# A change to a kernel

A Trainium2 kernel in Tile for eight cores. Each change is traced through the code before it is run; then its result is given, and at the end why.

## The inputs

From the reference program:

~~~python
D_MODEL = 1024
BATCH = 1
SEQ = 2048
DEPTH = 1
DEC_BATCH = 1
DEC_SEQ = 512
PAST_LEN = 128
N_META = 16
EPS = 1e-6
CONV_WIDTH = 3 * D_MODEL // 8
CONV_HEADS = 6
POOL_GROUPS = 4
POOL_WINDOWS = (2, 4, 8, 16)
POOL_WIDTH = 3 * D_MODEL // 8
POOL_GROUP_DIM = POOL_WIDTH // POOL_GROUPS
FOURIER_HEADS = 4
FOURIER_WIDTH = D_MODEL - CONV_WIDTH - POOL_WIDTH
FOURIER_HEAD_DIM = FOURIER_WIDTH // FOURIER_HEADS
MIX_WIDTH = CONV_WIDTH + POOL_WIDTH + FOURIER_WIDTH
IN_WIDTH = 3 * CONV_WIDTH + POOL_WIDTH + FOURIER_WIDTH
D_FF = -(-8 * D_MODEL // (3 * 256)) * 256
kernel_name = "hymba_conv_pool_fourier_encoder"
_drawn_inputs = setup_float32
def setup_float32(seed: int = 0) -> dict:
    key = jax.random.key(0)
    ks = jax.random.split(key, 16)
    f32 = jnp.float32
    nrm = lambda k, shape, s: jax.random.normal(k, shape, f32) * s
    return {
        "x_prompt": nrm(ks[0], (BATCH, SEQ, D_MODEL), 1.0),
        "x_sample": nrm(ks[1], (DEC_BATCH, DEC_SEQ, D_MODEL), 1.0),
        "meta_tokens": nrm(ks[2], (N_META, D_MODEL), 1.0),
        "norm1_g": 1.0 + nrm(ks[3], (DEPTH, D_MODEL), 0.02),
        "w_in": nrm(ks[4], (DEPTH, D_MODEL, IN_WIDTH), D_MODEL ** -0.5),
        "conv_w": nrm(ks[5], (DEPTH, 3, CONV_WIDTH), 3 ** -0.5),
        "pool_w": nrm(ks[6], (DEPTH, POOL_GROUPS, POOL_GROUP_DIM, POOL_GROUP_DIM), POOL_GROUP_DIM ** -0.5),
        "pool_scale": 1.0 + nrm(ks[7], (DEPTH, POOL_WIDTH), 0.1),
        "mix_g": 1.0 + nrm(ks[8], (DEPTH, MIX_WIDTH), 0.02),
        "w_out": nrm(ks[9], (DEPTH, MIX_WIDTH, D_MODEL), MIX_WIDTH ** -0.5),
        "norm2_g": 1.0 + nrm(ks[10], (DEPTH, D_MODEL), 0.02),
        "w_gate_up": nrm(ks[11], (DEPTH, D_MODEL, 2 * D_FF), D_MODEL ** -0.5),
        "w_down": nrm(ks[12], (DEPTH, D_FF, D_MODEL), D_FF ** -0.5),
        "final_g": 1.0 + nrm(ks[13], (D_MODEL,), 0.02),
    }
def setup_float32(seed=0):
    import zlib
    import numpy as np
    out = dict(_drawn_inputs(seed))
    spreads = {}
    factors = {'norm1_g': 2.941, 'mix_g': 3.879, 'norm2_g': 5.215, 'final_g': 2.739}
    for name, (base, spread) in spreads.items():
        noise = np.random.default_rng([zlib.crc32(name.encode()), seed]).standard_normal(out[name].shape)
        drawn = base * np.exp(spread * noise) if base else spread * noise
        out[name] = __import__('jax').numpy.asarray(drawn.astype(out[name].dtype))
    for name, factor in factors.items():
        out[name] = (out[name] * factor).astype(out[name].dtype)
    return out
def setup_inputs():
    return {k: jnp.asarray(v).astype(jnp.bfloat16) for k, v in setup_float32(0).items()}
~~~

## The kernel

This version passes the check below. Lines that stand in the diff are not repeated here, as marked.

~~~python
from contextlib import ExitStack
import ml_dtypes
import numpy as np
import concourse.bass as bass
from concourse import mybir
BF = mybir.dt.bfloat16
F32 = mybir.dt.float32
ACTF = mybir.ActivationFunctionType
ALU = mybir.AluOpType
D = 1024
LP, LS = 2064, 528
NP_, NS = 129, 33
NT = 2 * (NP_ + NS)
NG = NP_ + NS
EPS = 1e-6
NDFF = 2816
NF = NDFF // 128
# ... lines 18 to 24 stand in the diff
            j = i if r else i + 23
            if j < 128:
                a[i, j] = 1
        rev = np.zeros((128, 128))
        for i in range(128):
# ... lines 30 to 36 stand in the diff
            if 0 <= j <= 15:
                p2a[16 + q, 16 + j] = 1
        for q in range(48):
            i = q if r else q + 23
            if i < 48:
                p2b[32 + q, i] = 1
                if 8 <= i < 40:
                    p2c[32 + q, i - 8] = 1
            j = 47 - q if r else 54 - q
            if 0 <= j <= 47:
                p2b[80 + q, 48 + j] = 1
                if 7 <= j < 39:
                    p2c[80 + q, 32 + j - 7] = 1
        p3d = np.zeros((128, 96))
        p3a = np.zeros((128, 23))
        for i in range(31):
            p3d[i, 64 + i] = 1
        if r == 0:
            for m in range(16):
# ... lines 56 to 64 stand in the diff
    t0 = np.zeros((8, 128, NT), np.float64)
    for r in range(8):
        k = NP_ * r + 1 + np.arange(NP_)
        ks = NS * r + 1 + np.arange(NS)
        def cs(n, kk, length):
            ang = 2 * np.pi * ((n[:, None] * kk[None, :]) % length) / length
            return np.cos(ang) / np.sqrt(length), np.sin(ang) / np.sqrt(length)
        for s in range(8):
            n = NP_ * s + 1 + np.arange(128)
            c, q = cs(n, k, LP)
            tm[r, :, s, :NP_], tm[r, :, s, NP_:] = c, q
            n = NS * s + 1 + np.arange(32)
            n = np.concatenate([n, LS - n])
            c, q = cs(n, ks, LS)
            ts[r, :, s, :NS], ts[r, :, s, NS:] = c, q
        t0[r, :64, NP_:NG] = ts[r, :, 0, :NS]
        t0[r, :64, NG + NP_:] = ts[r, :, 0, NS:]
        n = np.array([NP_ * (i + 1) for i in range(15)] + [0])
        rows = 64 + np.array(list(range(15)) + [30])
        c, q = cs(n, k, LP)
        t0[r, rows, :NP_], t0[r, rows, NG:NG + NP_] = c, q
        n = np.array([NS * (i + 1) for i in range(15)] + [0])
        rows = 64 + np.array(list(range(15, 30)) + [30])
        c, q = cs(n, ks, LS)
        t0[r, rows, NP_:NG], t0[r, rows, NG + NP_:] = c, q
    b = ml_dtypes.bfloat16
    return tm.astype(b), ts.astype(b), t0.astype(b)
def _head_tables():
    a = np.arange(64)
    ang = 2 * np.pi * ((a[:, None] * a[None, :]) % 64) / 64
    out = np.zeros((128, 3, 128))
    for h in range(2):
        s = slice(64 * h, 64 * h + 64)
        out[s, 0, s] = np.cos(ang) / 8
# ... lines 99 to 123 stand in the diff
    groups = [list(range(8))]
    x, xs = ins["x_prompt"][0], ins["x_sample"][0]
    meta = ins["meta_tokens"]
# ... lines 127 to 149 stand in the diff
        psp = top.enter_context(tc.psum_pool(name="psp", bufs=8))
        def ps_tile():
            return psp.tile([128, 512], F32, name="ps")
        early = ExitStack()
# ... lines 154 to 199 stand in the diff
            sync.dma_start(out=wout[:, :, 512 * h:512 * h + 512], in_=wo_src[:, :, 512 * h:512 * h + 512])
        gu_src = w_gu.rearrange("(k p) c -> p k c", p=128)
        gut = []
        def load_gu(i):
            t = gup.tile([128, 8, 512], BF, name="gu")
            sync.dma_start(out=t[:, :, 0:256], in_=gu_src[:, :, 256 * i:256 * i + 256])
            sync.dma_start(out=t[:, :, 256:512], in_=gu_src[:, :, NDFF + 256 * i:NDFF + 256 * i + 256])
# ... lines 207 to 243 stand in the diff
        xo = per.tile([128, 8, NT], BF, name="xo")
        def outview(t, c0=0):
            return (t[:, c0:c0 + NT].rearrange("p (g c) -> p g c", g=2)[:, :, 0:NP_],
                    t[:, c0:c0 + NT].rearrange("p (g c) -> p g c", g=2)[:, :, NP_:NG])
        def inview(t):
            m = t[:, 2:288].rearrange("p (g c) -> p g c", g=2)[:, :, 6:6 + NP_]
            s = t[:, 290:384].rearrange("p (g c) -> p g c", g=2)[:, :, 6:6 + NS]
            return m, s
        for k in range(8):
# ... lines 253 to 329 stand in the diff
            return m, s
# ... lines 331 to 470 stand in the diff
            o = 128 * (f % 2)
            pg, pu = ps_tile(), ps_tile()
            for k in range(8):
# ... lines 474 to 479 stand in the diff
            act.activation(sg[:], gs[:], ACTF.Silu)
# ... lines 481 to 486 stand in the diff
            sq3 = late.tile([128, 8, 128], BF, name=f"sq3_{ci}")
            for j in range(8):
                ps = ps_tile()
                for f in range(NF):
                    pe.matmul(ps[:, 0:n], wdn[:, f, 128 * j:128 * j + 128], actT[:, f, c0:c1], start=(f == 0), stop=(f == NF - 1))
                h3f = wk.tile([128, 128], F32, name="h3f")
                for s0, s1, rev in SEGS[ci]:
                    o = h3f[:, s0:s1]
                    if rev:
                        o = o[:, ::-1]
                    dve.tensor_tensor(o, ps[:, s0:s1], h2[:, j, c0 + s0:c0 + s1], op=ALU.add)
                act.activation(sq3[:, j, :n], h3f[:, :n], ACTF.Square)
                dve.tensor_scalar(h3[:, j, :n], h3f[:, :n], gfin[:, j:j + 1], None, op0=ALU.mult)
            rp = ps_tile()
# ... lines 501 to 508 stand in the diff
                pe.matmul(tp[j // 4][0:n, 128 * (j % 4):128 * (j % 4) + 128], h3[:, j, :n], idt[:], start=True, stop=True)
            act.activation(ob[0:n, 0:512], tp[0][0:n, :], ACTF.Copy, scale=rr[0:n])
            dve.tensor_scalar(ob[0:n, 512:1024], tp[1][0:n, :], rr[0:n], None, op0=ALU.mult)
            orec = late.tile([128, 8, D], BF, name=f"orec_{ci}")
            with tc.collective(replica_groups=groups, shared_outs=[orec[0:n]], sems=1) as cc:
                (sem,) = cc.sems
                inc = cc.remote_dma_broadcast_einops(orec[0:n], ob[0:n, :], remote_sem=sem, repeat="R p f -> S p R f")
                cc.wait_inc(sem, inc, acquire=[orec[0:n]])
            emit_out(nc, outs, orec, ci)
def emit_out(nc, outs, orec, ci):
    o0, o1 = outs[0][0], outs[1][0]
    q = (nc.sync, nc.scalar)
    for r in range(8):
        e = q[r % 2]
        if ci == 0:
            lo = NP_ * r + 1 - 16
            s = max(0, -lo)
            e.dma_start(out=o0[lo + s:lo + 128, :], in_=orec[s:128, r, :])
        elif ci == 1:
            t = NP_ * r + 129 - 16
            e.dma_start(out=o0[t:t + 1, :], in_=orec[0:1, r, :])
            lo = NS * r + 1 - 16
            s = max(0, -lo)
            e.dma_start(out=o1[lo + s:lo + NS, :], in_=orec[1 + s:1 + NS, r, :])
            hi = LP - NP_ * r - 1 - 16
            e.dma_start(out=o0[hi - 93:hi + 1, :], in_=orec[34:128, r, :][:, :])
        else:
            hi = LP - NP_ * r - 95 - 16
            m = 35 if r < 7 else 34
            e.dma_start(out=o0[hi - m + 1:hi + 1, :], in_=orec[35 - m:35, r, :])
            hi = LS - NS * r - 1 - 16
            m = 33 if r < 7 else 32
            e.dma_start(out=o1[hi - m + 1:hi + 1, :], in_=orec[35 + 33 - m:68, r, :])
~~~

## The check

Each version is built for the chip and then run in the instruction-level simulator with its race detector on. The run must end, and the outputs must be finite and agree with the reference within bounds. A version can fail by a data race, a semaphore race, a deadlock, NaN or inf, wrong values, a read of memory that it has not written, or a refusal by the build. The simulator fills memory that was never written with NaN and refuses most reads of bytes that still belong to an earlier tile. Tile gives a tile its slot at its first write; tiles of one tag take their slots in the order in which the code first writes them, while other ready work may be reordered; a deadlock over slots is found when the kernel is built.

## Change 1, to the kernel above

~~~diff
--- before.py
+++ after.py
@@ -18,7 +18,7 @@
 def input_shard_spec():
     return {}
 def _perm_tables():
-    out = np.zeros((8, 128, 567), np.float32)
+    out = np.zeros((8, 128, 727), np.float32)
     for r in range(8):
         a = np.zeros((128, 128))
         for i in range(128):
@@ -30,7 +30,7 @@
             rev[i, 127 - i] = 1
         p2a = np.zeros((128, 32))
         p2b = np.zeros((128, 96))
-        p2c = np.zeros((128, 64))
+        p2c = np.zeros((128, 96))
         for q in range(16):
             p2a[q, q] = 1
             j = 15 - q if r else 22 - q
@@ -56,9 +56,9 @@
                 p3a[30 + m, m + 7] = 1
                 if m >= 1:
                     p3d[30 + m, m - 1] = 1
-        out[r] = np.concatenate([a, rev, p2a, p2b, p2c, p3d, p3a], axis=1)
+        out[r] = np.concatenate([a, rev, p2a, p2b, p2c, p3d, p3a, np.eye(128)], axis=1)
     return out.astype(ml_dtypes.bfloat16)
-PA, PJ, P2A, P2B, P2C, P3D, P3A = 0, 128, 256, 288, 384, 448, 544
+PA, PJ, P2A, P2B, P3D, P3A, PI = 0, 128, 256, 288, 480, 576, 599
 def _dft_tables():
     tm = np.zeros((8, 128, 8, 2 * NP_), np.float64)
     ts = np.zeros((8, 64, 8, 2 * NS), np.float64)
@@ -99,25 +99,61 @@
         out[s, 1, s] = np.sin(ang) / 8
         out[s, 2, s] = -np.sin(ang) / 8
     return out.astype(ml_dtypes.bfloat16)
-def _inv_counts():
-    out = np.zeros((8, 128, 3, NT), np.float32)
-    wins = (2, 4, 8, 16)
+BANDS = ((0, 0, NP_), (128, NP_ - 16, 16), (128, NG, NG), (256, NP_, NS), (256, NG + 97, 65))
+NB = sum(w for _, _, w in BANDS)
+def _band_tables():
+    out = np.zeros((8, 128, 4, NB), np.float64)
     for r in range(8):
-        pos = {}
-        for length, w, base in ((LP, NP_, 0), (LS, NS, NP_)):
-            n = w * r + 1 + np.arange(w)
-            pos[base] = (n, length)
-            pos[base + NG] = (length - n, length)
-        for base, (n, length) in pos.items():
-            for g, win in enumerate(wins):
-                left, right = win // 2, win - 1 - win // 2
-                cnt = np.minimum(n + right, length - 1) - np.maximum(n - left, 0) + 1
-                for f in range(96):
-                    row = 96 * g + f
-                    out[r, row % 128, row // 128, base:base + len(n)] = 1.0 / cnt
+        src = {}
+        for c in range(144):
+            src[c] = (0, NP_ * r - 7 + c)
+            src[144 + c] = (1, LP - 1 - NP_ * r - (c - 7))
+        for c in range(48):
+            src[288 + c] = (2, NS * r - 7 + c)
+            src[336 + c] = (3, LS - 1 - NS * r - (c - 7))
+        dst = {}
+        for j in range(NP_):
+            dst[j] = (0, NP_ * r + 1 + j)
+            dst[NG + j] = (1, LP - 1 - NP_ * r - j)
+        for j in range(NS):
+            dst[NP_ + j] = (2, NS * r + 1 + j)
+            dst[NG + NP_ + j] = (3, LS - 1 - NS * r - j)
+        where = {}
+        for c, s in src.items():
+            where[s] = c
+        for g, win in enumerate((2, 4, 8, 16)):
+            left, right = win // 2, win - 1 - win // 2
+            full = np.zeros((384, NT))
+            for o, (seg, n) in dst.items():
+                last = (LP if seg < 2 else LS) - 1
+                lo, hi = max(n - left, 0), min(n + right, last)
+                for m in range(lo, hi + 1):
+                    full[where[(seg, m)], o] = 1.0 / (hi - lo + 1)
+                full[where[(seg, n)], o] -= 1.0
+            c = 0
+            used = np.zeros_like(full)
+            for k0, o0, w in BANDS:
+                out[r, :, g, c:c + w] = full[k0:k0 + 128, o0:o0 + w]
+                used[k0:k0 + 128, o0:o0 + w] = 1
+                c += w
+            assert not (full * (1 - used)).any()
     return out
+def _mixer_tables():
+    tm, ts, t0 = _dft_tables()
+    tsf = np.zeros((8, 128, 8 * 2 * NS), np.float32)
+    tsf[:, :64] = ts.astype(np.float32).reshape(8, 64, -1)
+    hd = np.broadcast_to(_head_tables().astype(np.float32).reshape(1, 128, 384), (8, 128, 384))
+    parts = [tm.astype(np.float32).reshape(8, 128, -1), tsf, t0.astype(np.float32), hd,
+             _band_tables().reshape(8, 128, -1)]
+    return np.concatenate(parts, axis=2).astype(ml_dtypes.bfloat16)
+TS0 = 8 * 2 * NP_
+T00 = TS0 + 8 * 2 * NS
+HD0 = T00 + NT
+BD0 = HD0 + 384
+TABW = BD0 + 4 * NB
 SEGS = (((0, 128, False),), ((0, 34, False), (34, 128, True)), ((0, 35, True), (35, 68, True)))
 CHUNKS = ((0, 128), (128, 256), (256, NT))
+POOL_PIECES = ((0, 0, 0, 96, 0), (1, 1, 0, 32, 96), (2, 1, 32, 64, 0), (3, 2, 0, 64, 64), (4, 2, 64, 32, 0), (5, 3, 0, 96, 32))
 def kernel(tc, ins, outs):
     nc = tc.nc
     sync, gp, dve, act, pe = nc.sync, nc.gpsimd, nc.vector, nc.scalar, nc.tensor
@@ -127,23 +163,7 @@
     w_in, w_out = ins["w_in"][0], ins["w_out"][0]
     w_gu, w_dn = ins["w_gate_up"][0], ins["w_down"][0]
     c_perm = nc.inline_tensor(_perm_tables(), name="c_perm")
-    tm, ts, t0 = _dft_tables()
-    c_tm = nc.inline_tensor(tm, name="c_tm")
-    c_ts = nc.inline_tensor(ts, name="c_ts")
-    c_t0 = nc.inline_tensor(t0, name="c_t0")
-    c_head = nc.inline_tensor(_head_tables(), name="c_head")
-    c_inv = nc.inline_tensor(_inv_counts(), name="c_inv")
-    c_id = nc.inline_tensor(np.eye(128).astype(ml_dtypes.bfloat16), name="c_id")
-    pid = nc.partition_id()
-    first = pid > 0
-    def off(v, lo, hi):
-        return nc.s_assert_within(v, lo, hi, skip_runtime_bounds_check_because="the core index is 0..7, which gives exactly this range")
-    a0 = off(pid * 129 - first * 23, 0, 880)
-    a1 = off(pid * 129 + 105, 105, 1008)
-    b0 = off(1911 - pid * 129, 1008, 1911)
-    b1 = off(2032 + first * 7 - pid * 129, 1136, 2032)
-    sa = off(pid * 33 - first * 23, 0, 208)
-    sb = off(464 + first * 7 - pid * 33, 240, 464)
+    c_tab = nc.inline_tensor(_mixer_tables(), name="c_tab")
     with ExitStack() as top:
         per = top.enter_context(tc.sbuf_pool(name="per", bufs=1))
         gup = top.enter_context(tc.sbuf_pool(name="gup", bufs=5))
@@ -154,46 +174,59 @@
         ea = early.enter_context(tc.sbuf_pool(name="early", bufs=1))
         s1 = ExitStack()
         e1 = s1.enter_context(tc.sbuf_pool(name="e1", bufs=1))
-        perm = e1.tile([128, 567], BF, name="perm")
+        perm = per.tile([128, 727], BF, name="perm")
+        idt = perm[:, PI:PI + 128]
         T = [e1.tile([128, D], BF, name=f"T{i}") for i in range(4)]
-        gains = e1.tile([44, 128], BF, name="gains")
-        idt = per.tile([128, 128], BF, name="idt")
+        g1row = e1.tile([8, 128], BF, name="g1row")
+        gains = e1.tile([36, 128], BF, name="gains")
+        act.dma_start(out=g1row[:], in_=ins["norm1_g"][0].rearrange("(j p) -> j p", p=128))
+        sync.dma_start(out=T[3][0:15, :], in_=x[113:113 + 129 * 14 + 1:129, :])
+        gp.dma_start(out=T[3][30:46, :], in_=meta[:, :])
+        pid = nc.partition_id()
+        first = pid > 0
+        def off(v, lo, hi):
+            return nc.s_assert_within(v, lo, hi, skip_runtime_bounds_check_because="the core index is 0..7, which gives exactly this range")
+        a0 = off(pid * 129 - first * 23, 0, 880)
+        a1 = off(pid * 129 + 105, 105, 1008)
+        b0 = off(1911 - pid * 129, 1008, 1911)
+        b1 = off(2032 + first * 7 - pid * 129, 1136, 2032)
+        sa = off(pid * 33 - first * 23, 0, 208)
+        sb = off(464 + first * 7 - pid * 33, 240, 464)
+        act.dma_start(out=perm[:], in_=c_perm[bass.ds(pid, 1), :, :].rearrange("o p c -> (o p) c"))
         sync.dma_start(out=T[0][:], in_=x[bass.ds(a0, 128), :])
         act.dma_start(out=T[1][:], in_=x[bass.ds(b0, 128), :])
-        gp.dma_start(out=perm[:], in_=c_perm[bass.ds(pid, 1), :, :].rearrange("o p c -> (o p) c"))
         sync.dma_start(out=T[2][0:16, :], in_=x[bass.ds(a1, 16), :])
         act.dma_start(out=T[2][16:32, :], in_=x[bass.ds(b1, 16), :])
         sync.dma_start(out=T[2][32:80, :], in_=xs[bass.ds(sa, 48), :])
         act.dma_start(out=T[2][80:128, :], in_=xs[bass.ds(sb, 48), :])
-        sync.dma_start(out=T[3][0:15, :], in_=x[113:113 + 129 * 14 + 1:129, :])
-        act.dma_start(out=T[3][15:30, :], in_=xs[17:17 + 33 * 14 + 1:33, :])
-        gp.dma_start(out=T[3][30:46, :], in_=meta[:, :])
-        gp.dma_start(out=idt[:], in_=c_id[:, :])
-        for row, n, src in ((0, 8, ins["norm1_g"][0]), (8, 8, ins["mix_g"][0]), (16, 8, ins["norm2_g"][0]),
-                            (24, 8, ins["final_g"]), (32, 3, ins["pool_scale"][0])):
+        gp.dma_start(out=T[3][15:30, :], in_=xs[17:17 + 33 * 14 + 1:33, :])
+        for row, n, src in ((0, 8, ins["mix_g"][0]), (8, 8, ins["norm2_g"][0]),
+                            (16, 8, ins["final_g"]), (24, 3, ins["pool_scale"][0])):
             gp.dma_start(out=gains[row:row + n, :], in_=src.rearrange("(j p) -> j p", p=128))
-        gp.dma_start(out=gains[35:44, :], in_=ins["conv_w"][0].rearrange("t (j p) -> (t j) p", p=128))
-        win = ea.tile([128, 8, 1792], BF, name="win")
+        gp.dma_start(out=gains[27:36, :], in_=ins["conv_w"][0].rearrange("t (j p) -> (t j) p", p=128))
         win_src = w_in.rearrange("(k p) c -> p k c", p=128)
-        for lo, hi in ((1536, 1792), (1152, 1536), (0, 384), (768, 1152), (384, 768)):
-            sync.dma_start(out=win[:, :, lo:hi], in_=win_src[:, :, lo:hi])
-        tmt = ea.tile([128, 8, 2 * NP_], BF, name="tmt")
-        tst = ea.tile([64, 8, 2 * NS], BF, name="tst")
-        t0t = ea.tile([128, NT], BF, name="t0t")
-        head = ea.tile([128, 3, 128], BF, name="head")
-        inv = ea.tile([128, 3, NT], F32, name="inv")
-        gp.dma_start(out=tmt[:], in_=c_tm[bass.ds(pid, 1)].rearrange("o p s c -> (o p) s c"))
-        gp.dma_start(out=tst[:], in_=c_ts[bass.ds(pid, 1)].rearrange("o p s c -> (o p) s c"))
-        gp.dma_start(out=t0t[:], in_=c_t0[bass.ds(pid, 1)].rearrange("o p c -> (o p) c"))
-        gp.dma_start(out=head[:], in_=c_head[:, :, :])
-        gp.dma_start(out=inv[:], in_=c_inv[bass.ds(pid, 1)].rearrange("o p s c -> (o p) s c"))
-        pw = ea.tile([128, 3, 384], BF, name="pw")
-        gp.memset(pw[:], 0.0)
-        pool_w = ins["pool_w"][0]
-        for g, pieces in enumerate((((0, 0, 96, 0),), ((0, 96, 32, 0), (1, 0, 64, 32)),
-                                    ((1, 64, 64, 0), (2, 0, 32, 64)), ((2, 32, 96, 0),))):
-            for kt, p0, n, r0 in pieces:
-                gp.dma_start(out=pw[p0:p0 + n, kt, 96 * g:96 * g + 96], in_=pool_w[g, r0:r0 + n, :])
+        def load_win(name, lo, hi):
+            t = ea.tile([128, 8, hi - lo], BF, name=name)
+            sync.dma_start(out=t[:], in_=win_src[:, :, lo:hi])
+            return t
+        w_f = load_win("w_f", 1536, 1792)
+        w_xa = load_win("w_xa", 0, 384)
+        w_gc = load_win("w_gc", 768, 1152)
+        w_p = load_win("w_p", 1152, 1536)
+        ones = per.tile([128, 128], BF, name="ones")
+        dve.memset(ones[:], 1.0)
+        epst = per.tile([128, 1], F32, name="epst")
+        dve.memset(epst[:], EPS)
+        act.preload_act_table_set("natural_log_exp_and_others")
+        onef = per.tile([1, 1], F32, name="onef")
+        dve.memset(onef[:], 1.0)
+        tab = ea.tile([128, TABW], BF, name="tab")
+        gp.dma_start(out=tab[:], in_=c_tab[bass.ds(pid, 1), :, :].rearrange("o p c -> (o p) c"))
+        pw = ea.tile([96, 6, 128], BF, name="pw")
+        dve.memset(pw[:], 0.0)
+        for q, g, c, n, o in POOL_PIECES:
+            gp.dma_start(out=pw[:, q, o:o + n], in_=ins["pool_w"][0][g, :, c:c + n])
+        w_gb = load_win("w_gb", 384, 768)
         wout = ea.tile([128, 8, D], BF, name="wout")
         wo_src = w_out.rearrange("(k p) c -> p k c", p=128)
         for h in range(2):
@@ -207,37 +240,26 @@
             gut.append(t)
         for i in range(5):
             load_gu(i)
-        ones = per.tile([128, 128], BF, name="ones")
-        dve.memset(ones[:], 1.0)
-        ones3 = ea.tile([128, 384], F32, name="ones3")
-        dve.memset(ones3[:], 1.0)
-        epst = per.tile([128, 1], F32, name="epst")
-        dve.memset(epst[:], EPS)
-        gps = ps_tile()
-        pe.matmul(gps[:, 0:44], gains[0:44, :], idt[0:44, 0:44], start=True, stop=True)
-        gcol = per.tile([128, 44], F32, name="gcol")
-        dve.tensor_copy(gcol[:], gps[:, 0:44])
-        g1, gmix, g2, gfin, pscale, cw = (gcol[:, 0:8], gcol[:, 8:16], gcol[:, 16:24], gcol[:, 24:32],
-                                          gcol[:, 32:35], gcol[:, 35:44])
+        def rstd(out, mean_sq, scale):
+            n = out.shape[0]
+            act.activation(out, mean_sq, ACTF.Ln, bias=epst[0:n], scale=scale)
+            act.activation(out, out, ACTF.Exp, scale=-0.5)
         nrow = (128, 128, 128, 46)
         ms = e1.tile([128, 4], F32, name="ms")
+        dve.memset(ms[:], 0.0)
         junk = e1.tile([128, D], BF, name="junk")
-        for i in range(4):
-            act.activation(junk[:nrow[i], :], T[i][:nrow[i], :], ACTF.Square, accum_out=ms[:nrow[i], i:i + 1])
-        hl = e1.tile([128, 4, 2], BF, name="hl")
-        hlb = e1.tile([128, 4, 2, 128], BF, name="hlb")
-        for i in range(4):
-            n = nrow[i]
-            dve.tensor_copy(hl[:n, i, 0:1], ms[:n, i:i + 1])
-            dve.tensor_tensor(hl[:n, i, 1:2], ms[:n, i:i + 1], hl[:n, i, 0:1], op=ALU.subtract)
-            dve.tensor_copy(hlb[:n, i], hl[:n, i, :].unsqueeze(2).to_broadcast([n, 2, 128]))
+        for i in (3, 0, 1, 2):
+            act.activation(junk[:nrow[i], :], T[i][:nrow[i], :], ACTF.Square, scale=1.0 / 32, accum_out=ms[:nrow[i], i:i + 1])
+        g1ps = ps_tile()
+        pe.matmul(g1ps[:, 0:8], g1row[:], idt[0:8, 0:8], start=True, stop=True)
+        g1 = per.tile([128, 8], F32, name="g1")
+        dve.tensor_copy(g1[:], g1ps[:, 0:8])
         def perm_mm(out_full, lhs_of):
             pe.matmul(out_full[:, 0:128], lhs_of(0, 128), perm[:, PA:PA + 128], start=True, stop=False)
             pe.matmul(out_full[:, 160:288], lhs_of(1, 128), perm[:, PJ:PJ + 128], start=False, stop=False)
             pe.matmul(out_full[:, 128:160], lhs_of(2, 128), perm[:, P2A:P2A + 32], start=False, stop=False)
-            pe.matmul(out_full[:, 288:384], lhs_of(2, 128), perm[:, P2B:P2B + 96], start=False, stop=False)
+            pe.matmul(out_full[:, 288:480], lhs_of(2, 128), perm[:, P2B:P2B + 192], start=False, stop=False)
             pe.matmul(out_full[:, 384:480], lhs_of(3, 46), perm[0:46, P3D:P3D + 96], start=False, stop=False)
-            pe.matmul(out_full[:, 384:448], lhs_of(2, 128), perm[:, P2C:P2C + 64], start=False, stop=False)
             pe.matmul(out_full[:, 0:23], lhs_of(3, 46), perm[0:46, P3A:P3A + 23], start=False, stop=False)
             pe.matmul(out_full[:, 288:311], lhs_of(3, 46), perm[0:46, P3A:P3A + 23], start=False, stop=True)
         xg = ea.tile([128, 8, 480], BF, name="xg")
@@ -253,77 +275,60 @@
             tp = ps_tile()
             perm_mm(tp, lambda i, n: T[i][0:n, 128 * k:128 * k + 128])
             dve.tensor_scalar(xg[:, k, :], tp[:, 0:480], g1[:, k:k + 1], None, op0=ALU.mult)
-            om, os_ = outview(xo[:, k])
-            im, is_ = inview(tp)
-            act.copy(om, im)
-            act.copy(os_, is_)
+            for o, i in zip(outview(xo[:, k]), inview(tp)):
+                act.copy(o, i)
+        hl = e1.tile([128, 4, 2], BF, name="hl")
+        hlb = e1.tile([128, 4, 2, 128], BF, name="hlb")
+        dve.tensor_copy(hl[:, :, 0], ms[:])
+        dve.tensor_tensor(hl[:, :, 1], ms[:], hl[:, :, 0], op=ALU.subtract)
+        dve.tensor_copy(hlb[:], hl[:].unsqueeze(3).to_broadcast([128, 4, 2, 128]))
         rps = ps_tile()
-        def acc_perm(dst):
-            def mm(c0, c1, i, n, p0, start, stop):
-                pe.matmul(dst[:, c0:c1], hlb[0:n, i, 0, :], perm[0:n, p0:p0 + c1 - c0], start=start, stop=False)
-                pe.matmul(dst[:, c0:c1], hlb[0:n, i, 1, :], perm[0:n, p0:p0 + c1 - c0], start=False, stop=stop)
-            mm(0, 128, 0, 128, PA, True, False)
-            mm(160, 288, 1, 128, PJ, False, False)
-            mm(128, 160, 2, 128, P2A, False, False)
-            mm(288, 384, 2, 128, P2B, False, False)
-            mm(0, 23, 3, 46, P3A, False, False)
-            mm(288, 311, 3, 46, P3A, False, True)
-        acc_perm(rps)
-        rtok = ps_tile()
-        mfull = e1.tile([128, 4, 128], BF, name="mfull")
-        dve.memset(mfull[:], 0.0)
-        dve.tensor_copy(mfull[:, 0, 0:120], perm[:, PA + 8:PA + 128])
-        dve.tensor_copy(mfull[:, 1, 120:128], perm[:, P2A:P2A + 8])
-        dve.tensor_copy(mfull[0:46, 2, 0:15], perm[0:46, P3A + 8:P3A + 23])
-        dve.tensor_copy(mfull[:, 3, 0:9], perm[:, P2A + 16 + 7:P2A + 32])
-        m1b = e1.tile([128, 128], BF, name="m1b")
-        dve.memset(m1b[:], 0.0)
-        dve.tensor_copy(m1b[:, 9:128], perm[:, PJ:PJ + 119])
-        p2cz = e1.tile([128, 96], BF, name="p2cz")
-        dve.memset(p2cz[:], 0.0)
-        dve.tensor_copy(p2cz[:, 0:64], perm[:, P2C:P2C + 64])
-        def tok_acc(col, m, terms):
-            seq = [(lh, i, n, h) for lh, i, n in terms for h in range(2)]
-            for q, (lh, i, n, h) in enumerate(seq):
-                pe.matmul(rtok[0:m, col:col + 1], lh, hl[0:n, i, h:h + 1], start=(q == 0), stop=(q == len(seq) - 1))
-        tok_acc(0, 128, [(mfull[:, 0, :], 0, 128), (mfull[:, 1, :], 2, 128), (mfull[0:46, 2, :], 3, 46)])
-        tok_acc(1, 128, [(m1b[:], 1, 128), (mfull[:, 3, :], 2, 128)])
-        tok_acc(2, 96, [(p2cz[:], 2, 128), (perm[0:46, P3D:P3D + 96], 3, 46)])
-        rt = ea.tile([128, 4], F32, name="rt")
-        dve.memset(rt[:], 1.0)
-        act.activation(rt[:, 0:2], rtok[:, 0:2], ACTF.Sqrt, bias=epst[:], scale=1.0 / D)
-        act.activation(rt[0:96, 2:3], rtok[0:96, 2:3], ACTF.Sqrt, bias=epst[0:96], scale=1.0 / D)
-        dve.reciprocal(rt[:, 0:3], rt[:, 0:3])
-        dve.tensor_scalar(rt[:, 3:4], rt[:, 1:2], -1.0, None, op0=ALU.mult)
+        def acc(c0, w, i, n, p0, start=False, stop=False):
+            for h in range(2):
+                pe.matmul(rps[:, c0:c0 + w], hlb[0:n, i, h, :], perm[0:n, p0:p0 + w],
+                          start=start and h == 0, stop=stop and h == 1)
+        acc(0, 128, 0, 128, PA, start=True)
+        acc(160, 128, 1, 128, PJ)
+        acc(128, 32, 2, 128, P2A)
+        acc(288, 192, 2, 128, P2B)
+        acc(384, 96, 3, 46, P3D)
+        acc(0, 23, 3, 46, P3A)
+        acc(288, 23, 3, 46, P3A, stop=True)
+        R = ea.tile([128, 480], F32, name="R")
+        rstd(R[:], rps[:, 0:480], 1.0)
         xab = ps_tile()
+        for c0, o in ((8, 0), (151, 256)):
+            for k in range(8):
+                pe.matmul(xab[:, o:o + 256], xg[:, k, c0:c0 + 128], w_f[:, k, :], start=(k == 0 and o == 0), stop=(k == 7 and o == 256))
+        rtps = ps_tile()
+        TOK = ((8, 128), (151, 128), (384, 96), (0, 128), (128, 128), (256, 128))
+        for q, (c0, w) in enumerate(TOK):
+            pe.matmul(rtps[0:w, q:q + 1], R[0:1, c0:c0 + w], onef[:], start=(q == 0), stop=(q == 5))
         xd = ps_tile()
         for k in range(8):
-            pe.matmul(xab[:, 0:256], xg[:, k, 8:136], win[:, k, 1536:1792], start=(k == 0), stop=(k == 7))
-        for k in range(8):
-            pe.matmul(xab[:, 256:512], xg[:, k, 151:279], win[:, k, 1536:1792], start=(k == 0), stop=(k == 7))
-        for k in range(8):
-            pe.matmul(xd[0:96, 0:256], xg[:, k, 384:480], win[:, k, 1536:1792], start=(k == 0), stop=(k == 7))
+            pe.matmul(xd[0:96, 0:256], xg[:, k, 384:480], w_f[:, k, :], start=(k == 0), stop=(k == 7))
+        rt = ea.tile([128, 7], F32, name="rt")
+        dve.tensor_copy(rt[:, 0:2], rtps[:, 0:2])
+        dve.tensor_copy(rt[0:96, 2:3], rtps[0:96, 2:3])
+        dve.tensor_copy(rt[:, 3:6], rtps[:, 3:6])
+        dve.tensor_scalar(rt[:, 6:7], rt[:, 1:2], -1.0, None, op0=ALU.mult)
         pay = ea.tile([128, 768], BF, name="pay")
         dve.memset(pay[96:128, 512:768], 0.0)
-        xa_s = ea.tile([128, 256], F32, name="xa_s")
+        xa_s = e1.tile([128, 256], F32, name="xa_s")
         act.activation(xa_s[:], xab[:, 0:256], ACTF.Copy, scale=rt[:, 0:1])
         dve.scalar_tensor_tensor(pay[:, 0:256], xab[:, 256:512], rt[:, 1:2], xa_s[:], op0=ALU.mult, op1=ALU.add)
-        dve.scalar_tensor_tensor(pay[:, 256:512], xab[:, 256:512], rt[:, 3:4], xa_s[:], op0=ALU.mult, op1=ALU.add)
         act.activation(pay[0:96, 512:768], xd[0:96, 0:256], ACTF.Copy, scale=rt[0:96, 2:3])
+        dve.scalar_tensor_tensor(pay[:, 256:512], xab[:, 256:512], rt[:, 6:7], xa_s[:], op0=ALU.mult, op1=ALU.add)
         rec = ea.tile([128, 8, 768], BF, name="rec")
         with tc.collective(replica_groups=groups, shared_outs=[rec[:]], sems=1) as cc:
             (sem,) = cc.sems
             inc = cc.remote_dma_broadcast_einops(rec[:], pay[:], remote_sem=sem, repeat="R p f -> S p R f")
             cc.wait_inc(sem, inc, acquire=[rec[:]])
-        R = ea.tile([128, 384], F32, name="R")
-        act.activation(R[:], rps[:, 0:384], ACTF.Sqrt, bias=epst[:], scale=1.0 / D)
-        dve.reciprocal(R[:], R[:])
-        Ro = ea.tile([128, NT], F32, name="Ro")
-        rm, rs = inview(R)
-        om, os_ = outview(Ro)
-        gp.tensor_copy(om, rm)
-        gp.tensor_copy(os_, rs)
-        Rc2 = ea.tile([128, 332], F32, name="Rc2")
+        gps = ps_tile()
+        pe.matmul(gps[:, 0:36], gains[:], idt[0:36, 0:36], start=True, stop=True)
+        gcol = per.tile([128, 36], F32, name="gcol")
+        act.copy(gcol[:], gps[:, 0:36])
+        gmix, g2, gfin, pscale, cw = gcol[:, 0:8], gcol[:, 8:16], gcol[:, 16:24], gcol[:, 24:27], gcol[:, 27:36]
         def cin(t):
             m = t[:, 2:288].rearrange("p (g c) -> p g c", g=2)[:, :, 5:136]
             s = t[:, 290:384].rearrange("p (g c) -> p g c", g=2)[:, :, 5:40]
@@ -331,140 +336,168 @@
         def cpk(t):
             v = t[:, 0:332].rearrange("p (g c) -> p g c", g=2)
             return v[:, :, 0:131], v[:, :, 131:166]
+        Ro = ea.tile([128, NT], F32, name="Ro")
+        Rc2 = ea.tile([128, 332], F32, name="Rc2")
         for o, i in zip(cpk(Rc2), cin(R)):
-            gp.tensor_tensor(o, i, i, op=ALU.mult)
+            dve.tensor_tensor(o, i, i, op=ALU.mult)
         s1.close()
         e2 = early.enter_context(tc.sbuf_pool(name="e2", bufs=2, reuse_waits="tile"))
-        dd = ea.tile([128, 3, NT], BF, name="dd")
-        pieces = {0: ((0, 96, 2), (96, 128, 4)), 1: ((0, 64, 4), (64, 128, 8)), 2: ((0, 32, 8), (32, 64, 16), (64, 128, 16))}
-        for t in range(3):
-            ps = ps_tile()
-            for k in range(8):
-                c0 = 1152 + 128 * t
-                pe.matmul(ps[:, 0:384], win[:, k, c0:c0 + 128], xg[:, k, 0:384], start=(k == 0), stop=(k == 7))
-            v = e2.tile([128, 384], F32, name="v")
-            cs = e2.tile([128, 385], F32, name="cs")
-            dsum = e2.tile([128, NT], F32, name="dsum")
-            dve.memset(cs[:, 0:1], 0.0)
-            dve.tensor_tensor(v[:], ps[:, 0:384], R[:], op=ALU.mult)
-            dve.tensor_tensor_scan(cs[:, 1:385], ones3[:], v[:], 0.0, op0=ALU.mult, op1=ALU.add)
-            for p0, p1, w in pieces[t]:
-                left = w // 2
-                for base, step, n, oc in ((0, 144, NP_, 0), (288, 48, NS, NP_)):
-                    hi0, lo0 = base + 8 + left, base + 8 - left
-                    for g in range(2):
-                        gp.tensor_tensor(dsum[p0:p1, NG * g + oc:NG * g + oc + n],
-                                         cs[p0:p1, hi0 + step * g:hi0 + step * g + n],
-                                         cs[p0:p1, lo0 + step * g:lo0 + step * g + n], op=ALU.subtract)
-            gp.tensor_tensor(dsum[:], dsum[:], inv[:, t], op=ALU.mult)
-            for o, a, b in zip(outview(dd[:, t]), outview(dsum[:]), inview(v[:])):
-                gp.tensor_tensor(o, a, b, op=ALU.subtract)
         mixin = ea.tile([128, 8, NT], F32, name="mixin")
-        def conv_mm(ps, c0):
+        def conv_mm(ps, w, t):
             (om, os_) = cpk(ps)
             for k in range(8):
                 im, is_ = cin(xg[:, k])
-                pe.matmul(om, win[:, k, c0:c0 + 128], im, start=(k == 0), stop=False)
-                pe.matmul(os_, win[:, k, c0:c0 + 128], is_, start=False, stop=(k == 7))
+                wk_ = w[:, k, 128 * t:128 * t + 128]
+                pe.matmul(om, wk_, im, start=(k == 0), stop=False)
+                pe.matmul(os_, wk_, is_, start=False, stop=(k == 7))
         ys = []
-        for t in range(3):
+        def conv_tile(t):
             pxa = ps_tile()
-            conv_mm(pxa, 128 * t)
-            xas = e2.tile([128, 332], F32, name="xas")
-            dve.tensor_tensor(xas[:], pxa[:, 0:332], Rc2[:], op=ALU.mult)
+            conv_mm(pxa, w_xa, t)
+            v = e2.tile([128, 336], F32, name="v")
+            dve.tensor_tensor(v[:, 0:332], pxa[:, 0:332], Rc2[:], op=ALU.mult)
             pgc = ps_tile()
-            conv_mm(pgc, 768 + 128 * t)
-            dve.tensor_tensor(xas[:], pgc[:, 0:332], xas[:], op=ALU.mult)
+            conv_mm(pgc, w_gc, t)
+            dve.tensor_tensor(v[:, 0:332], pgc[:, 0:332], v[:, 0:332], op=ALU.mult)
             y = e2.tile([128, 2, 164], F32, name="y")
-            p2 = xas[:].rearrange("p (g c) -> p g c", g=2)
-            dve.tensor_scalar(y[:], p2[:, :, 1:165], cw[:, 3 + t:4 + t], None, op0=ALU.mult)
-            for g in range(2):
-                wl = cw[:, t:t + 1] if g == 0 else cw[:, 6 + t:7 + t]
-                wr = cw[:, 6 + t:7 + t] if g == 0 else cw[:, t:t + 1]
-                dve.scalar_tensor_tensor(y[:, g], p2[:, g, 0:164], wl, y[:, g], op0=ALU.mult, op1=ALU.add)
-                dve.scalar_tensor_tensor(y[:, g], p2[:, g, 2:166], wr, y[:, g], op0=ALU.mult, op1=ALU.add)
+            act.activation(y[:], v[:, 0:332].rearrange("p (g c) -> p g c", g=2)[:, :, 1:165], ACTF.Copy, scale=cw[:, 3 + t:4 + t])
+            pl = v[:].rearrange("p (g c) -> p g c", g=2)[:, :, 0:164]
+            pr = v[:, 2:330].rearrange("p (g c) -> p g c", g=2)
+            dve.scalar_tensor_tensor(y[:], pl, cw[:, t:t + 1], y[:], op0=ALU.mult, op1=ALU.add)
+            dve.scalar_tensor_tensor(y[:], pr, cw[:, 6 + t:7 + t], y[:], op0=ALU.mult, op1=ALU.add)
             yr = ea.tile([128, NT], F32, name=f"yr{t}")
             om, os_ = outview(yr)
             rm, rs = outview(Ro)
             gp.tensor_tensor(om, y[:, :, 0:NP_], rm, op=ALU.mult)
             gp.tensor_tensor(os_, y[:, :, 131:164], rs, op=ALU.mult)
             ys.append(yr)
+        conv_tile(0)
+        for o, i in zip(outview(Ro), inview(R)):
+            gp.tensor_copy(o, i)
+        xp = ea.tile([128, 3, 384], BF, name="xp")
+        for q in range(3):
+            ps = ps_tile()
+            for k in range(8):
+                pe.matmul(ps[:, 0:384], xg[:, k, 128 * q:128 * q + 128], w_p[:, k, :], start=(k == 0), stop=(k == 7))
+            act.activation(xp[:, q], ps[:, 0:384], ACTF.Copy, scale=rt[:, 3 + q:4 + q])
+        conv_tile(1)
+        conv_tile(2)
+        dd = ea.tile([96, 4, NT], BF, name="dd")
+        for g in range(4):
+            ps = ps_tile()
+            c = BD0 + g * NB
+            for q, (k0, o0, w) in enumerate(BANDS):
+                pe.matmul(ps[0:96, o0:o0 + w], xp[:, k0 // 128, 96 * g:96 * g + 96], tab[:, c:c + w],
+                          start=(q == 0), stop=(q == len(BANDS) - 1))
+                c += w
+            (act.copy if g % 2 else dve.tensor_copy)(dd[:, g], ps[0:96, 0:NT])
+        mixb = ea.tile([128, 8, NT], BF, name="mixb")
+        def square(t):
+            sqm = e2.tile([128, NT], BF, name="sqm", bufs=3)
+            act.activation(sqm[:], mixin[:, t], ACTF.Square)
+            return sqm
+        def branch_norm(lo, sq, width):
+            ps = ps_tile()
+            for q, s in enumerate(sq):
+                pe.matmul(ps[:, 0:NT], ones[:], s[:], start=(q == 0), stop=(q == len(sq) - 1))
+            rr = ea.tile([128, NT], F32, name=f"rr{lo}")
+            rstd(rr[:], ps[:, 0:NT], 1.0 / width)
+            for t in range(lo, lo + len(sq)):
+                dve.scalar_tensor_tensor(mixb[:, t], mixin[:, t], gmix[:, t:t + 1], rr[:], op0=ALU.mult, op1=ALU.mult)
+        psq = []
+        for j in range(3):
+            ps = ps_tile()
+            for h in range(2):
+                q = 2 * j + h
+                pe.matmul(ps[:, 0:NT], pw[:, q, :], dd[:, POOL_PIECES[q][1], :], start=(h == 0), stop=(h == 1))
+            act.activation(mixin[:, 3 + j], ps[:, 0:NT], ACTF.Copy, scale=pscale[:, j:j + 1])
+            psq.append(square(3 + j))
+        def gate_b(t):
+            ps = ps_tile()
+            om, os_ = outview(ps)
+            for k in range(8):
+                im, is_ = inview(xg[:, k])
+                w = w_gb[:, k, 128 * t:128 * t + 128]
+                pe.matmul(om, w, im, start=(k == 0), stop=False)
+                pe.matmul(os_, w, is_, start=False, stop=(k == 7))
+            dve.tensor_tensor(mixin[:, t], ps[:, 0:NT], ys[t][:], op=ALU.mult)
+        gate_b(0)
+        branch_norm(3, psq, 384)
         csd = ea.tile([128, 2, NT], BF, name="csd")
+        tmv = tab[:, 0:TS0].rearrange("p (s c) -> p s c", s=8)
+        tsv = tab[0:64, TS0:T00].rearrange("p (s c) -> p s c", s=8)
+        hv = tab[:, HD0:BD0].rearrange("p (s c) -> p s c", s=3)
         for ft in range(2):
             ps = ps_tile()
             f0 = 128 * ft
-            pe.matmul(ps[:, 0:NT], rec[0:96, 0, 512 + f0:512 + f0 + 128], t0t[0:96, :], start=True, stop=False)
+            pe.matmul(ps[:, 0:NT], rec[0:96, 0, 512 + f0:512 + f0 + 128], tab[0:96, T00:HD0], start=True, stop=False)
             for s in range(8):
-                pe.matmul(ps[:, 0:NP_], rec[:, s, f0:f0 + 128], tmt[:, s, 0:NP_], start=False, stop=False)
-                pe.matmul(ps[:, NG:NG + NP_], rec[:, s, 256 + f0:256 + f0 + 128], tmt[:, s, NP_:], start=False, stop=False)
+                pe.matmul(ps[:, 0:NP_], rec[:, s, f0:f0 + 128], tmv[:, s, 0:NP_], start=False, stop=False)
+                pe.matmul(ps[:, NG:NG + NP_], rec[:, s, 256 + f0:256 + f0 + 128], tmv[:, s, NP_:], start=False, stop=False)
             sv = ps[:, 0:NT].rearrange("p (g c) -> p g c", g=2)[:, :, NP_:NG]
             for s in range(1, 8):
                 pe.matmul(sv, rec[0:64, s, 512 + f0:512 + f0 + 128],
-                          tst[:, s, :].rearrange("p (g c) -> p g c", g=2), start=False, stop=(s == 7))
+                          tsv[:, s, :].rearrange("p (g c) -> p g c", g=2), start=False, stop=(s == 7))
             act.copy(csd[:, ft], ps[:, 0:NT])
+        gate_b(1)
+        fsq = []
         for ft in range(2):
             ps = ps_tile()
-            pe.matmul(ps[:, 0:NG], head[:, 0, :], csd[:, ft, 0:NG], start=True, stop=False)
-            pe.matmul(ps[:, NG:NT], head[:, 0, :], csd[:, ft, 0:NG], start=False, stop=False)
-            pe.matmul(ps[:, 0:NG], head[:, 2, :], csd[:, ft, NG:NT], start=False, stop=False)
-            pe.matmul(ps[:, NG:NT], head[:, 1, :], csd[:, ft, NG:NT], start=False, stop=True)
+            pe.matmul(ps[:, 0:NG], hv[:, 0, :], csd[:, ft, 0:NG], start=True, stop=False)
+            pe.matmul(ps[:, NG:NT], hv[:, 0, :], csd[:, ft, 0:NG], start=False, stop=False)
+            pe.matmul(ps[:, 0:NG], hv[:, 2, :], csd[:, ft, NG:NT], start=False, stop=False)
+            pe.matmul(ps[:, NG:NT], hv[:, 1, :], csd[:, ft, NG:NT], start=False, stop=True)
             act.copy(mixin[:, 6 + ft], ps[:, 0:NT])
-        for j in range(3):
-            ps = ps_tile()
-            ks = {0: (0, 1), 1: (0, 1, 2), 2: (1, 2)}[j]
-            for q, kt in enumerate(ks):
-                pe.matmul(ps[:, 0:NT], pw[:, kt, 128 * j:128 * j + 128], dd[:, kt, :], start=(q == 0), stop=(q == len(ks) - 1))
-            act.activation(mixin[:, 3 + j], ps[:, 0:NT], ACTF.Copy, scale=pscale[:, j:j + 1])
-        for t in range(3):
-            ps = ps_tile()
-            om, os_ = outview(ps)
-            for k in range(8):
-                im, is_ = inview(xg[:, k])
-                w = win[:, k, 384 + 128 * t:512 + 128 * t]
-                pe.matmul(om, w, im, start=(k == 0), stop=False)
-                pe.matmul(os_, w, is_, start=False, stop=(k == 7))
-            dve.tensor_tensor(mixin[:, t], ps[:, 0:NT], ys[t][:], op=ALU.mult)
-        mixb = ea.tile([128, 8, NT], BF, name="mixb")
-        for lo, hi, width in ((3, 6, 384), (6, 8, 256), (0, 3, 384)):
-            ps = ps_tile()
-            for t in range(lo, hi):
-                sqm = e2.tile([128, NT], BF, name="sqm")
-                act.activation(sqm[:], mixin[:, t], ACTF.Square)
-                pe.matmul(ps[:, 0:NT], ones[:], sqm[:], start=(t == lo), stop=(t == hi - 1))
-            rr = ea.tile([128, NT], F32, name=f"rr{lo}")
-            act.activation(rr[:], ps[:, 0:NT], ACTF.Sqrt, bias=epst[:], scale=1.0 / width)
-            dve.reciprocal(rr[:], rr[:])
-            for t in range(lo, hi):
-                dve.scalar_tensor_tensor(mixb[:, t], mixin[:, t], gmix[:, t:t + 1], rr[:], op0=ALU.mult, op1=ALU.mult)
+            fsq.append(square(6 + ft))
+        gate_b(2)
+        branch_norm(6, fsq, 256)
+        asq = [square(t) for t in range(3)]
         h2 = per.tile([128, 8, NT], F32, name="h2")
         hg = per.tile([128, 8, NT], BF, name="hg")
         sq2 = per.tile([128, 8, NT], BF, name="sq2")
-        for jg in ((0, 1, 2, 3, 4, 5), (6, 7)):
-            pss = {j: ps_tile() for j in jg}
-            for part in ((3, 4, 5), (6, 7), (0, 1, 2)):
-                for j in jg:
-                    for k in part:
-                        pe.matmul(pss[j][:, 0:NT], wout[:, k, 128 * j:128 * j + 128], mixb[:, k],
-                                  start=(k == 3), stop=(k == 2))
-            for j in jg:
-                dve.tensor_tensor(h2[:, j], pss[j][:, 0:NT], xo[:, j], op=ALU.add)
-                act.activation(hg[:, j], h2[:, j], ACTF.Copy, scale=g2[:, j:j + 1])
-                act.activation(sq2[:, j], h2[:, j], ACTF.Square)
+        pss = {j: ps_tile() for j in range(6)}
+        def wo_mm(j, part):
+            for k in part:
+                pe.matmul(pss[j][:, 0:NT], wout[:, k, 128 * j:128 * j + 128], mixb[:, k], start=(k == 3), stop=(k == 2))
+        def finish_h2(j):
+            dve.tensor_tensor(h2[:, j], pss[j][:, 0:NT], xo[:, j], op=ALU.add)
+            act.activation(hg[:, j], h2[:, j], ACTF.Copy, scale=g2[:, j:j + 1])
+        def sq_h2(j):
+            act.activation(sq2[:, j], h2[:, j], ACTF.Square)
+        for j in range(6):
+            wo_mm(j, (3, 4, 5))
+            if j == 2:
+                branch_norm(0, asq, 384)
+        for j in range(6):
+            wo_mm(j, (6, 7))
+        for j in range(6):
+            wo_mm(j, (0, 1, 2))
+            finish_h2(j)
+        for j in range(3):
+            sq_h2(j)
+        for j in (6, 7):
+            pss[j] = ps_tile()
+            wo_mm(j, (3, 4, 5, 6, 7, 0, 1, 2))
+            finish_h2(j)
+            sq_h2(j - 3)
+        for j in (5, 6, 7):
+            sq_h2(j)
         early.close()
         late = top.enter_context(tc.sbuf_pool(name="late", bufs=1, reuse_waits="tile"))
         wk = top.enter_context(tc.sbuf_pool(name="wk", bufs=3, reuse_waits="tile"))
-        for i in range(5, NF // 2):
-            load_gu(i)
         wdn = late.tile([128, NF, D], BF, name="wdn")
         wd_src = w_dn.rearrange("(k p) c -> p k c", p=128)
-        for q in range(11):
-            act.dma_start(out=wdn[:, 2 * q:2 * q + 2, :], in_=wd_src[:, 2 * q:2 * q + 2, :])
-        rps2 = ps_tile()
-        for j in range(8):
-            pe.matmul(rps2[:, 0:NT], ones[:], sq2[:, j], start=(j == 0), stop=(j == 7))
+        def load_dn(a, b):
+            sync.dma_start(out=wdn[:, a:b, :], in_=wd_src[:, a:b, :])
+        for i in range(5, NF // 2):
+            load_dn(4 * (i - 5), min(4 * (i - 4), NF))
+            load_gu(i)
         r2 = late.tile([128, NT], F32, name="r2")
-        act.activation(r2[:], rps2[:, 0:NT], ACTF.Sqrt, bias=epst[:], scale=1.0 / D)
-        dve.reciprocal(r2[:], r2[:])
+        def norm2():
+            ps = ps_tile()
+            for j in range(8):
+                pe.matmul(ps[:, 0:NT], ones[:], sq2[:, j], start=(j == 0), stop=(j == 7))
+            rstd(r2[:], ps[:, 0:NT], 1.0 / D)
         actT = late.tile([128, NF, NT], BF, name="actT")
         for f in range(NF):
             t = gut[f // 2]
@@ -474,6 +507,9 @@
                 pe.matmul(pg[:, 0:NT], t[:, k, o:o + 128], hg[:, k], start=(k == 0), stop=(k == 7))
             for k in range(8):
                 pe.matmul(pu[:, 0:NT], t[:, k, 256 + o:384 + o], hg[:, k], start=(k == 0), stop=(k == 7))
+            if f == 0:
+                norm2()
+                act.preload_act_table_set("silu_and_others")
             gs = wk.tile([128, NT], F32, name="gs")
             dve.tensor_tensor(gs[:], pg[:, 0:NT], r2[:], op=ALU.mult)
             sg = wk.tile([128, NT], BF, name="sg")
@@ -481,6 +517,7 @@
             us = wk.tile([128, NT], BF, name="us")
             dve.tensor_tensor(us[:], pu[:, 0:NT], r2[:], op=ALU.mult)
             dve.tensor_tensor(actT[:, f], sg[:], us[:], op=ALU.mult)
+        act.preload_act_table_set("natural_log_exp_and_others")
         for ci, (c0, c1) in enumerate(CHUNKS):
             n = c1 - c0
             h3 = late.tile([128, 8, 128], BF, name=f"h3_{ci}")
@@ -501,8 +538,7 @@
             for j in range(8):
                 pe.matmul(rp[0:n, 0:1], sq3[:, j, :n], ones[:, 0:1], start=(j == 0), stop=(j == 7))
             rr = late.tile([128, 1], F32, name=f"rr_{ci}")
-            act.activation(rr[0:n], rp[0:n, 0:1], ACTF.Sqrt, bias=epst[0:n], scale=1.0 / D)
-            dve.reciprocal(rr[0:n], rr[0:n])
+            rstd(rr[0:n], rp[0:n, 0:1], 1.0 / D)
             ob = late.tile([128, D], BF, name=f"ob_{ci}")
             tp = [ps_tile(), ps_tile()]
             for j in range(8):
~~~

### Trace

1. Hunks in diff order.
- `_perm_tables`: 567 to 727 columns; `p2c` padded to 96; `np.eye(128)` appended; `P2C` dropped, `PI` added.
- `_band_tables`, `_mixer_tables`, `BANDS`, `POOL_PIECES`: one bf16 table of `TABW` columns replaces tmt, tst, t0t, head and inv.
- Loads: `perm` moves to `per`, `idt` becomes a view of it; `g1row` and 36-row `gains`; `win` split into `w_f`, `w_xa`, `w_gc`, `w_p`, `w_gb`; `pw` is now [96, 6, 128].
- Norm 1: `rstd` by Ln and Exp, `ms` cleared, `hl`/`hlb` in whole-tile copies, `R` 480 wide, `rtps` by fp32 matmuls from `R`, `rt` 7 wide.
- After the collective: `gps` later; `Ro` and `Rc2` filled differently.
- Middle: scan pooling replaced by band matmuls on `xp`; `conv_tile`, `gate_b`, `square`, `branch_norm` interleaved; `sqm` has bufs=3.
- Output projection: `wo_mm`, `finish_h2`, `sq_h2`; `load_dn` on sync; `norm2` inside the f loop; table preloads.

2. Do the permutation offsets agree? Widths are 128+128+32+96+96+96+23+128 = 727. The starts are 0, 128, 256, 288, 384, 480, 576, 599, matching `P3D` 480, `P3A` 576 and `PI` 599. `perm[:, P2B:P2B + 192]` covers p2b and p2c. In `perm_mm` the first matmul clears the bank's bits, columns 0 to 479 are each overwritten once, and the writes at 384:480, 0:23 and 288:311 then add. The order of p2c and p3d is swapped, which leaves the sum unchanged.

3. Is any partial tile read before writing in the norm? `T[3]` holds rows 0 to 45 (0:15, 15:30, 30:46) and is read as 46 rows. `dve.memset(ms[:], 0.0)` covers `ms[46:128, 3]`, which `dve.tensor_copy(hl[:, :, 0], ms[:])` reads. Square with scale 1/32 makes each sum the mean over 1024, so `rstd(R[:], rps[:, 0:480], 1.0)` has the right scale. An empty column gives Ln(EPS), which is finite. All 480 columns of `rps` are written: 0:128, 160:288, 128:160, 288:480.

4. The token scales: `rtps` has q = 0 with start on 128 partitions, so the bank's bits are clear in all four quadrants; q = 1 to 5 write other columns and overwrite. Operands are `R[0:1, c0:c0+w]` and `onef` [1, 1], both fp32 in SBUF. `rt[96:128, 2]` stays unwritten, and its only read is `rt[0:96, 2:3]`. In `xab`, the second half begins without start onto bits that the first start cleared, so it overwrites. That closes.

5. Are the band tables complete? NB = 129+16+162+33+65 = 405. Forward output j reads input columns j to j+15. Output 112 ends at 127, and output 113 at 128, where the band (128, 113, 16) begins. Reverse output 96 ends at 144+111 = 255, and 97 crosses to 256, where the band at NG+97 begins. For the samples, j = 32 reaches column 47 of 48. TABW = 2064+528+324+384+1620 = 4920. `xp` is 3 by 384 and 96*g+96 ends at 384. All of it closes.

6. Does the convolution keep left and right taps? `v` is [128, 336] with 0:332 written. `pl` has group stride 168: columns 0..163 and 168..331. `pr` takes 2..165 and 166..329. The centre takes 1..164 and 167..330. The forward half has left `cw[t]` and right `cw[6+t]`; the reversed half has `cw[t]` on 168..331 and `cw[6+t]` on 166..329, as the removed `wl`/`wr` had. No read passes 331, so the unwritten 332..335 stay untouched.

7. Who writes `Ro` before its first read? The old code ran `gp.tensor_copy(om, rm)` and `gp.tensor_copy(os_, rs)` into `Ro` before any convolution. The new code creates `Ro = ea.tile([128, NT], F32, name="Ro")`, and the loop following it is `for o, i in zip(cpk(Rc2), cin(R))`, which writes `Rc2` only. The body of `conv_tile` ends with
`rm, rs = outview(Ro)`, `gp.tensor_tensor(om, y[:, :, 0:NP_], rm, op=ALU.mult)` and `gp.tensor_tensor(os_, y[:, :, 131:164], rs, op=ALU.mult)`.
The calls stand as: `conv_tile(0)`; then `for o, i in zip(outview(Ro), inview(R)): gp.tensor_copy(o, i)`; then later `conv_tile(1)` and `conv_tile(2)`.

8. Could scheduling repair this? `conv_tile` is an ordinary function that emits its instructions when called, so for t = 0 the two reads of `Ro` are traced ahead of the copies. A dependency follows code order: the copy is a write after that read, so it must come behind it. With t = 0, `rm` names columns 0:129 and 162:291, `rs` names 129:162 and 291:324, and together they are all 324 columns of `Ro`, none written. No other line writes the name `Ro`; the hunk is printed without a gap from the tile's creation to these reads. For t = 1 and 2 the copies come first and the product is right. Only `yr0` is affected, and it reaches `mixin[:, 0]` in `gate_b(0)`.

9. What form does that take? The reads have no earlier writer, and the tile gets its slot only at a first write that stands later. Whether the builder or the simulator reports it, the fault is a read of unwritten memory; if read as NaN it would spread through `yr0`, `mixin[:, 0]`, `asq`, `rr0` and `mixb`. A builder that treats the slot as a cycle is a lesser possibility.

10. Remaining places, briefly. `sqm` with three slots: `psq` holds three until `branch_norm(3, psq, 384)`, `fsq` two until `branch_norm(6, fsq, 256)`, and `asq` follows, so no cycle. PSUM: six `pss` plus the tile of `branch_norm(0, ...)` make seven of eight, and `finish_h2` frees banks before j = 6 and 7 need many. `wo_mm` runs 3,4,5, then 6,7, then 0,1,2, with start at 3 and stop at 2, each j in its own bank. `load_dn` covers 0..22 in steps of four; `load_gu(5)` waits for the first gate tiles, whose readers need no `wdn`. `r2` is written in `norm2` before `gs` reads it.

11. GpSimd legality: the new copies read `R` and write `Ro`, both SBUF, so the Trainium skill's PSUM rule that GpSimd cannot touch PSUM is kept. `dve` squares `R` from SBUF too. The large tables shrink (10,488 bytes of old tables to 9,840) and `ones3` goes, and space likely does not press.

12. Forecast: the certain fault is the read of `Ro` in `conv_tile(0)` ahead of the copies that fill it. It holds on every schedule, since code order defines the dependency. The expected first failure is a read of memory never written; a build-time cycle over the slot, or NaN reported as such, is the next likeliest form.

Verdict before the run: it reads memory that it has not written, or goes out of bounds (chance of passing: 3 in 100).

### Result

The version read memory that it had not written, or went out of bounds.

~~~text
concourse.bass_interp.WorkerFailure: Worker process crashed during simulation: 2 (exit code 1), 5 (exit code 1)
Worker 2 raised RuntimeError: Attempt to read data for sbuf tensor Ro_363 (id: 42) accessed memory that's uninitialized
(The other workers' errors are in this exception's `raised`, and on stderr.)
~~~

## Trying a fix

Steps 7 and 8 found this fault: the message's uninitialized `Ro_363` (id 42), raised by worker 2, is the tile `Ro` that `conv_tile(0)` reads through `rm` and `rs` before the `gp.tensor_copy` loop fills it. The copies have to precede the first call.

~~~diff
--- before.py
+++ after.py
@@ -372,7 +372,7 @@
             gp.tensor_tensor(os_, y[:, :, 131:164], rs, op=ALU.mult)
             ys.append(yr)
-        conv_tile(0)
         for o, i in zip(outview(Ro), inview(R)):
             gp.tensor_copy(o, i)
+        conv_tile(0)
         xp = ea.tile([128, 3, 384], BF, name="xp")
         for q in range(3):
~~~

The two copies write columns 0:129 with 162:291 and 129:162 with 291:324, all 324 columns of `Ro`, before any multiply reads them. Their source `R` is written in all 480 columns, and both tiles lie in SBUF, where GpSimd may work. No tile, slot or byte is added. The remaining risk is a second fault that the crash hid in the rewritten pooling or the early reads, which the trace found sound, or in the numeric bounds. Chance of passing: 88 in 100.

The patched version passed the check.

The pass confirms that filling `Ro` before `conv_tile(0)` is enough for this check, and that no second fault stopped that run; the patched version was not run on a chip. The patch cures the fault and adds no more order than the first multiply needs. It keeps all the rest of change 1 and gives up nothing that the code shows. The printed lines show no other place to mend.

## Why change 1 failed

The deciding rule is that a read needs an earlier write in code order: a write that the code places after the read is ordered behind it and cannot supply it. It comes from the code, the message and the passing run. Before change 1 the same order protected these lines, since the copies stood ahead of the convolution loop. A chip would be harmed: by the code, `yr0` would be `y` times whatever bytes lie in the tile (not run).

The trace in hindsight. The forecast was right. Steps 7 and 8 decided it. The result settles the doubt of step 9: the build accepted the kernel without a slot cycle, and the simulator refused the read before any NaN could spread through `rr0` and `mixb`. The patched version leaves everything else as it was, so its pass agrees with the outcomes that steps 2 to 6, 10 and 11 expected for table offsets, tap order, slots and space, though it tests none of their arguments alone. The trace named no second fault, and none showed.

To carry over. When straight code becomes a helper called several times and a tile's filling lines are moved among the calls, check, for each call and the first above all, that whatever the helper reads is written earlier in code order, either before that call or inside it ahead of the read.
